# A change to a kernel

A Trainium2 kernel in Tile. Each change is traced through the code before it is run; then its result is given, and at the end why.

## The inputs

From the reference program:

~~~python
D_MODEL = 1024
BATCH = 1
SEQ = 1024
DEPTH = 1
PLE_DIM = 256
NORM_EPS = 1e-6
S5_WIDTH = 512
S5_GROUP = 16
S5_GROUPS = S5_WIDTH // S5_GROUP
S5_STATE = 64
S5_DT_MIN = 1e-3
S5_DT_MAX = 1e-1
LRU_WIDTH = 1280
LRU_HEADS = 10
LRU_HEAD_DIM = LRU_WIDTH // LRU_HEADS
LRU_C = 8.0
CONV_WIDTH = 4
IN_SPLITS = (
    S5_WIDTH,
    2 * S5_WIDTH,
    2 * S5_WIDTH + LRU_WIDTH,
    2 * S5_WIDTH + 2 * LRU_WIDTH,
    2 * S5_WIDTH + 2 * LRU_WIDTH + D_MODEL,
)
IN_COLS = 2 * S5_WIDTH + 2 * LRU_WIDTH + 2 * D_MODEL
kernel_name = 'hybrid_s5_rglru_gated_parallel'
~~~

The reference program's inputs, by name, type and shape:

~~~text
x: float32 [1, 1024, 1024]
p: float32 [1, 1, 1024, 256]
g_pre: float32 [1, 1024]
w_in: float32 [1, 1024, 5632]
s5_a_re: float32 [1, 32, 64]
s5_a_im: float32 [1, 32, 64]
s5_log_dt: float32 [1, 32]
s5_b_re: float32 [1, 32, 64, 16]
s5_b_im: float32 [1, 32, 64, 16]
s5_c_re: float32 [1, 32, 16, 64]
s5_c_im: float32 [1, 32, 16, 64]
s5_d: float32 [1, 512]
w_glu: float32 [1, 512, 1024]
w_bs: float32 [1, 512, 1024]
conv_w: float32 [1, 4, 1280]
conv_b: float32 [1, 1280]
lru_w_a: float32 [1, 10, 128, 128]
lru_b_a: float32 [1, 1280]
lru_w_x: float32 [1, 10, 128, 128]
lru_b_x: float32 [1, 1280]
lru_lambda: float32 [1, 1280]
w_bl: float32 [1, 1280, 1024]
w_out: float32 [1, 1024, 1024]
g_post: float32 [1, 1024]
w_ple: float32 [1, 256, 1024]
w_ple_gate: float32 [1, 1024, 1024]
~~~

## The kernel

This version passes the check below. Parts that the changes do not touch are left out, as marked.

~~~python
import math
from contextlib import ExitStack
import concourse.bass as bass
import concourse.tile as tile
from concourse import mybir
from concourse._compat import with_exitstack
from concourse.masks import make_identity
F32 = mybir.dt.float32
F32R = mybir.dt.float32r
I32 = mybir.dt.int32
AF = mybir.ActivationFunctionType
ALU = mybir.AluOpType
PSUM = bass.MemoryType.PSUM
DRAM = bass.MemoryType.DRAM
P = 128
NT = 1024
HT = 512
ND = 8
NS = 4
NL = 10
EPS = 1e-6
MAGIC = 12582912.0
# ... lines 23 to 25 left out
TWO_PI = (6.28125, 0.0019340515136718750, 1.2552365660667419e-06, -4.6957524e-10)
CPAR = (("g_pre", 8), ("g_post", 8), ("lam", 10), ("b_a", 10), ("b_x", 10), ("conv_b", 10), ("conv_w", 40))
SPAR = (("a_re", 48), ("a_im", 48), ("log_dt", 48), ("d_skip", 32), ("b", 1024), ("c", 1024))
F_ROWS = (0, 1, 4, 2, 5, 3, 6, 7)
def weight_plan():
    blocks, quads = [], []
    def chunk(names):
        first = len(blocks)
        blocks.extend(names)
        return (first, len(names))
    def cut(c):
        for o in range(0, c[1], 4):
            quads.append(("plain", c, o, min(4, c[1] - o)))
    def col(name, m, ks):
        return [(name, k, m) for k in ks]
    def plain(names):
        for o in range(0, len(names), 8):
            cut(chunk(names[o:o + 8]))
    for m in range(0, ND, 2):
        plain(col("w_ple", m, range(2)) + col("w_ple", m + 1, range(2)))
    lo, hi = range(4), range(4, ND)
    plain(col("w_in", 0, lo) + col("w_in", 1, lo))
    plain(col("w_in", 2, lo) + col("w_in", 0, hi))
    plain(col("w_in", 1, hi) + col("w_in", 2, hi))
    plain(col("w_in", 3, range(ND)))
    for m in (*range(36, 44), *range(28, 36), 4, 5):
        plain(col("w_in", m, range(ND)))
    def gated(m, head):
        c = chunk(col("w_in", m, range(ND)))
        quads.append(("plain", c, 0, 4))
        if head >= 0:
            plain([("w_a", head, 0), ("w_x", head, 0)])
        quads.append(("plain", c, 4, 4))
    for m in range(NL):
        gated(8 + m, m - 1)
        plain(col("w_in", 18 + m, range(ND)))
    gated(6, NL - 1)
    plain(col("w_in", 7, range(ND)))
    hi2 = range(8, NL)
    for ks in (lo, hi2, hi):
        if ks is hi2:
            plain([b for m in range(0, ND, 2) for b in col("w_bl", m, hi2)])
            continue
        for m in (0, 4):
            plain(col("w_bl", m, ks) + col("w_bl", m + 2, ks))
    for j in range(NS):
        plain(col("w_glu", 4 + j, range(NS)) + col("w_glu", j, range(NS)))
    for m in range(0, ND, 2):
        c0, c1 = (chunk(col("w_bl", m + i, range(8))) for i in range(2))
        for part in ("O2", "S1", "P", "S3", "S4", "A22"):
            if part == "P":
                plain(col("w_bl", m, hi2) + col("w_bl", m + 1, hi2))
            else:
                quads.append((part, c0, c1, 4))
    for n in range(0, ND, 2):
        plain([b for d in F_ROWS[n:n + 2] for b in col("w_bs", d, range(NS))])
    def outs(m, ks):
        cut(chunk(col("w_out", m, ks) + col("w_out", m + 2, ks)))
    for m, ks in ((0, lo), (4, lo), (0, hi)):
        outs(m, ks)
    for m in range(0, ND, 2):
        c0, c1 = (chunk(col("w_out", m + i, range(ND))) for i in range(2))
        quads.extend((part, c0, c1, 4) for part in ("O2", "S3", "S1", "O4" if m else "S4"))
    for m, ks in ((1, hi), (5, hi), (4, hi)):
        outs(m, ks)
    cs = [chunk(col("w_ple_gate", m, range(ND))) for m in range(ND)]
    for h in range(2):
        if not h:
            for ks in (lo, hi):
                cut(chunk(col("w_ple_gate", 0, ks) + col("w_ple_gate", 1, ks)))
        for c in cs[0 if h else 2:]:
            cut(c)
    return blocks, quads
BLOCKS, QUADS = weight_plan()
FIRST = ("O2",)
def chunk_users():
    last, begun = {}, {}
    for i, q in enumerate(QUADS):
        for c in q[1:2] if q[0] == "plain" else q[1:3]:
            if q[0] in FIRST or q[0] == "plain" and q[2] == 0:
                begun[c] = i
            last[begun[c], c] = i
    return last
LAST = chunk_users()
class Weights:
    RING = 6
    RAW = 4
    BY_DMA = ("w_bs", "w_out", "w_ple_gate")
    def __init__(self, ctx, tc, src):
        self.nc = tc.nc
        self.src = src
        self.rawp = ctx.enter_context(tc.tile_pool(name="wraw", bufs=self.RAW))
        self.tmp = ctx.enter_context(tc.tile_pool(name="wtmp", bufs=1))
        self.ring = ctx.enter_context(tc.tile_pool(name="wring", bufs=self.RING))
# ... lines 120 to 128 left out
    def load(self, c):
        if c[1] == 2:
            t = self.tmp.tile([P, 2 * P], F32, tag="rawg", name=f"wraw{self.loads}")
        else:
            t = self.rawp.tile([P, 8 * P], F32, tag="raw", name=f"wraw{self.loads}")
        self.loads += 1
        self.nc.sync.dma_start(t[:, :c[1] * P], self.src[:, c[0] * P:(c[0] + c[1]) * P])
        return t
    def fetch(self, upto):
        while self.fetched <= min(upto, len(QUADS) - 1):
            q = QUADS[self.fetched]
            need = 2 if q[0] in FIRST else 1 if q[0] == "plain" and q[2] == 0 else 0
            small = need == 1 and q[1][1] == 2
            live = self.live[small] = [i for i in self.live[small] if i >= len(self.done) - len(self.owed)]
            if need + len(live) > (1 if small else self.RAW):
                return
            for c in q[1:1 + need]:
                live.append(LAST[self.fetched, c])
                self.raws[c] = self.load(c)
            self.fetched += 1
    def sum(self, upto):
        G = self.nc.gpsimd
        while len(self.ready) <= min(upto, len(QUADS) - 1):
            i = len(self.ready)
            self.fetch(i)
            q = QUADS[i]
            s = self.sums
            if q[0] == "O2" and len(self.done) < i:
                return
            def add(name, a, b, op, into=None):
                if into is None:
                    s[name] = self.tmp.tile([P, HT], F32, tag=name, name=f"w{name}_{i}")
                else:
                    s[name] = s[into]
                G.tensor_tensor(s[name], s[a], s[b], op)
            if q[0] == "plain":
                _, c, o, n = q
                self.ready.append((self.raws[c][:, o * P:(o + n) * P], n))
                continue
            if q[0] in FIRST:
                r0, r1 = (self.raws[c] for c in q[1:3])
                s.update(A11=r0[:, :HT], A12=r0[:, HT:], A21=r1[:, :HT], A22=r1[:, HT:])
            if q[0] == "O2":
                self.lows(i)
                add("S1", "A21", "A22", ALU.add)
                add("S2", "S1", "A11", ALU.subtract)
            if q[0] in ("S4", "O4"):
                add("S4", "A12", "S2", ALU.subtract, "S2")
            if q[0] == "S3":
                add("S3", "A11", "A21", ALU.subtract, "A21")
            self.ready.append((s[q[0].replace("O", "S")], 4))
    def make(self, upto):
        nc = self.nc
        while len(self.done) <= min(upto, len(QUADS) - 1):
            i = len(self.done)
            self.sum(i)
            src, n = self.ready[i]
            t = self.ring.tile([P, 2, 4, P], F32R, tag="q", name=f"wq{i}")
            hi = t[:, 0].rearrange("p b m -> p (b m)")[:, :n * P]
            lo = t[:, 1].rearrange("p b m -> p (b m)")[:, :n * P]
            nc.scalar.activation(hi, src, AF.Copy)
            q = QUADS[i]
            if q[0] == "plain" and BLOCKS[q[1][0]][0] in self.BY_DMA and i < len(QUADS) - 2 * ND:
                nc.scalar.activation(lo, src, AF.Copy, scale=-1.0)
                nc.gpsimd.dma_start(lo.bitcast(F32), src, accum_op=ALU.add)
            else:
                self.owed.append((i, lo, src, hi))
            self.done.append(t)
    def lows(self, upto):
        while self.owed and self.owed[0][0] <= upto:
            _, lo, src, hi = self.owed.pop(0)
            self.nc.vector.tensor_tensor(lo, src, hi.bitcast(F32), ALU.subtract)
    def next(self):
        self.make(self.pos)
        self.lows(self.pos)
        t = self.done[self.pos]
        n = QUADS[self.pos][3]
        self.pos += 1
        return [(t[:, 0, b, :], t[:, 1, b, :]) for b in range(n)]
    def ahead(self, held=1):
        n = self.pos + self.RING - 1 - held
        self.make(n)
        self.lows(n - 1)
        self.fetch(n + 8)
        self.sum(n + 2)
# ... lines 214 to 224 left out
):
    nc = tc.nc
    V, S, G, T = nc.vector, nc.scalar, nc.gpsimd, nc.tensor
    const = ctx.enter_context(tc.tile_pool(name="const", bufs=1))
    dram = ctx.enter_context(tc.tile_pool(name="dram", bufs=1, space=DRAM))
    px = ctx.enter_context(tc.tile_pool(name="px", bufs=2, space=PSUM))
    wide_ctx = ExitStack()
    pw2 = wide_ctx.enter_context(tc.tile_pool(name="pw2", bufs=3, space=PSUM))
    W = Weights(ctx, tc, w)
    pages = ctx.enter_context(tc.tile_pool(name="pages", bufs=1))
    page_pool = {i: pages for i in range(14)}
    def page(i, name, dt=F32R):
        return page_pool[i].tile([P, 2 * NT], dt, tag=f"pg{i}", name=name)
    ple_d = dram.tile([ND, P, NT], F32, name="ple_d")
    sgl_d = dram.tile([ND, P, NT], F32, name="sgl_d")
    sgs_d = dram.tile([ND, P, NT], F32, name="sgs_d")
    sil_d = dram.tile([NS, P, NT], F32, name="sil_d")
    ms_d = dram.tile([ND, P, NT], F32, name="ms_d")
    u_d = dram.tile([NS, 8, 16, 8, P], F32, name="u_d")
    y_d = dram.tile([NS, 8, 8, 16, P], F32, name="y_d")
    pt_d = dram.tile([2, 8, 32 * P], F32, name="pt_d")
    def cst(shape, name, value=None, dt=F32):
        t = const.tile(shape, dt, name=name)
        if value is not None:
            V.memset(t, value)
        return t
# ... lines 251 to 265 left out
    HALF = [slice(0, HT), slice(HT, NT)]
    def split(hi, lo, src, eng=None):
        S.activation(hi, src, AF.Copy)
        (eng or V).tensor_tensor(lo, src, hi.bitcast(F32), ALU.subtract)
    def three(ps, wb, xb, start, stop, more=False, xl_last=False):
        (wh, wl), (xh, xl) = wb, xb
        T.matmul(ps, wh, xh, start=start, stop=False, skip_group_check=more)
        for a, b in ((wl, xh), (wh, xl)) if xl_last else ((wh, xl), (wl, xh)):
            T.matmul(ps, a, b, start=False, stop=stop and a is (wh if xl_last else wl), skip_group_check=more)
    def wide(name):
        return pw2.tile([P, NT], F32, tag="pw2", name=name)
    def bank(name):
        return pp.tile([P, HT], F32, tag="pp", name=name)
    bg = []
    def tick():
        for g in list(bg):
            if next(g, bg) is bg:
                bg.remove(g)
    def drain():
        while bg:
            tick()
    def plain(nk, rhs, name, halves=(0, 1), wblocks=None):
        ps = {h: bank(f"ps_{name}_{h}") for h in halves}
        k = 0
        while k < nk:
            if wblocks is None:
                W.ahead()
            for wb in (wblocks or W.next()):
                for h in halves:
                    three(ps[h], wb, rhs(k, h), k == 0, k == nk - 1)
                k += 1
            if wblocks is None:
                tick()
        return ps
    def two(nk, rhs, name, pre=lambda k: None, ps=None):
# ... lines 301 to 315 left out
        return ps
    def rows(rhs, name, nk=ND, between=lambda q: False):
        ps = wide(f"ps_{name}")
        k, held = 0, 1
# ... lines 320 to 329 left out
    def tok_rstd(v, ssqs, n, name, res, diag):
        nch = n // P
        ps = px.tile([P, HT], F32, tag="px", name=f"pst_{name}")
# ... lines 333 to 349 left out
        for h in range(n // HT):
            pb = px.tile([P, HT], F32, tag="px", name=f"psb_{name}_{h}")
# ... lines 352 to 354 left out
        yield
    def pexp(take, src, n):
        x0, kf, q, e, m1 = (take(n) for _ in range(5))
        si = take(n).bitcast(I32)
# ... lines 359 to 386 left out
    def weave(*gens):
        gens = list(gens)
        while gens:
            for g in list(gens):
                if next(g, weave) is weave:
                    gens.remove(g)
            yield
    def quarter(t):
        return t.rearrange("p (k n) -> p k n", n=HT)
    tc.swap_default_side()
    edge = ctx.enter_context(tc.tile_pool(name="edge", bufs=1))
    edge.tile([P, 120], F32, name="edge")
    s5x = ExitStack()
    sk = s5x.enter_context(tc.tile_pool(name="sk", bufs=1))
    pctx = ExitStack()
    prob = pctx.enter_context(tc.tile_pool(name="prob", bufs=1))
    pro = pctx.enter_context(tc.tile_pool(name="pro", bufs=1))
    x_half = [pool.tile([P, 4, NT], F32, name=f"xt{i}") for i, pool in enumerate((pro, prob))]
    def xt(k, s=slice(0, NT)):
        return x_half[k // 4][:, k % 4, s]
    def two_rows(i, name, dt=F32):
        return page(i, name, dt).rearrange("p (k n) -> p k n", k=2)
# ... lines 409 to 414 left out
    NPAR = sum(n for _, n in SPAR)
    NPT = NPAR - 2048
    pt = scratch[:, :NPT]
    braw = page(7, "braw", F32)
    ET = mybir.EngineType
    ctx.enter_context(tc.manual_schedule(engines={ET.PE, ET.DVE, ET.Activation, ET.Pool}))
    sgn = sk.tile([P, 1], F32, name="sgn")
    bb = sk.tile([P, 512], F32, name="bb")
    d_skip = sk.tile([16, 32], F32, name="d_skip")
    r8 = sk.tile([P, 16], F32, name="r8")
    sinp = sk.tile([P, 160], F32, name="sinp")
    cosp = sk.tile([P, 160], F32, name="cosp")
    pw = sk.tile([P, 2, 9, 32], F32, name="pw")
    toep = sk.tile([P, 4, P], F32, name="toep")
    tq = sk.tile([P, 4, 32], F32, name="tq")
# ... lines 430 to 432 left out
    warm = px.tile([P, HT], F32, tag="px", name="warm")
    for _ in range(8):
        T.matmul(warm[:, :P], ones, ones, start=True, stop=True)
    def load_x(ks):
        for k in ks:
            nc.sync.dma_start(xt(k), x[k * P:(k + 1) * P, :])
# ... lines 439 to 451 left out
    def weights(upto):
        W.make(upto)
        W.lows(upto)
# ... lines 455 to 462 left out
    def g32(t):
        return t.rearrange("p (g c) -> p g c", g=32)
    pw_r, pw_i = pw[:, 0], pw[:, 1]
    bb_1 = g32(bb)
    def s5_params():
        used = [NPT]
        def take(n):
            used[0] += n
            assert used[0] <= 2 * NT
            return scratch[:, used[0] - n:used[0]]
# ... lines 473 to 480 left out
        ex1, _ = yield from pexp(take, ex_in, 58)
# ... lines 482 to 507 left out
        def magnitude():
            mg_in = take(48)
            V.tensor_tensor(mg_in, pv["a_re"], dt, ALU.mult)
            yield
            V.tensor_scalar(mg_in[:, 32:48], mg_in[:, 32:48], 8.0, None, ALU.mult)
            yield
            ex2.extend((yield from pexp(take, mg_in, 48)))
# ... lines 515 to 530 left out
        S.activation(sn, ph, AF.Sin, scale=0.5)
        S.activation(cs, ph, AF.Sin, scale=-0.5, bias=halfpi)
# ... lines 533 to 574 left out
        G.tensor_tensor(zi, zi, den, ALU.mult)
        def wide(t, sign):
            if sign:
                s_ = take(32)
                G.tensor_tensor(s_, t, sgn.to_broadcast([P, 32]), ALU.mult)
                t = s_
            return t.unsqueeze(2).to_broadcast([P, 32, 16])
# ... lines 582 to 586 left out
        def powers_zoh():
            V.tensor_tensor(pz[:, 0], rv, z_r, ALU.mult)
            V.tensor_tensor(pt_[:, 0], iv, z_i, ALU.mult)
            V.tensor_tensor(pz[:, 0], pz[:, 0], pt_[:, 0], ALU.subtract)
            V.tensor_tensor(pz[:, 1], rv, z_i, ALU.mult)
            V.tensor_tensor(pt_[:, 1], iv, z_r, ALU.mult)
            V.tensor_tensor(pz[:, 1], pz[:, 1], pt_[:, 1], ALU.add)
            V.tensor_tensor(pz[:, 1], pz[:, 1], sgn.unsqueeze(2).to_broadcast([P, 8, 32]), ALU.mult)
# ... lines 595 to 601 left out
    turned = []
    def turn():
        pzt = turned[1]
        ps = px.tile([P, HT], F32, tag="px", name="pwT")
        for n in range(4):
            T.transpose(ps[:, n * P:(n + 1) * P], pzt[:, n * P:(n + 1) * P], ident)
        pzs = pzt[:, 1024:1536]
        S.activation(pzs, ps, AF.Copy)
        nc.sync.dma_start(pt_d.rearrange("r (h q) (g n) -> (q g) (r h) n", h=2, n=P),
                          pzs.rearrange("p (m n) -> p m n", n=P))
    prep = s5_params()
    def prep_all(n):
        for i, _ in enumerate(prep):
            if i % n == n - 1:
                yield
    adds = []
    def square(k):
        sq = sqs[k % 2][:, k // 2 % 2] if k else ssq
        if k in (1, 3):
            (V if k == 1 else G).tensor_tensor(sq, xt(k), xt(k), ALU.mult)
        else:
            S.activation(sq, xt(k), AF.Square)
        if k:
            adds.append(sq)
    def add_squares(left):
        while len(adds) > left:
            V.tensor_tensor(ssq, ssq, adds.pop(0), ALU.add)
    rb = []
    ssqs = [ssq]
    stats = tok_rstd(pro.tile([P, 4 * ND], F32, name="rs_pre"), ssqs, NT, "pre", rb, sdp[:, 1])
    hq = {}
    def hplain(k, h):
        hi, lo = hq[f"B{1 + k // 4}{1 + h}"]
        return hi[:, k % 4, :], lo[:, k % 4, :]
    def h_hi(k):
        for h in range(2):
            xs = xt(k, HALF[h])
            V.scalar_tensor_tensor(xs, xs, gpre[:, k:k + 1], rb[h], ALU.mult, ALU.mult)
            S.activation(hplain(k, h)[0], xs, AF.Copy)
    def h_lo(k):
        for h in range(2):
            hi, lo = hplain(k, h)
            (G if h and k else V).tensor_tensor(lo, xt(k, HALF[h]), hi.bitcast(F32), ALU.subtract)
    def h_pages(names):
        for n, i0 in names:
            hq[n] = [quarter(page(i0 + j, f"h{n}{j}")) for j in range(2)]
    rows_ps = []
    def evict(m):
        sb = ple_sb[m // 2][:, m % 2]
        S.activation(sb, rows_ps[m], AF.Copy)
        nc.sync.dma_start(ple_d[m], sb)
    A, E, Q = square, evict, weights
    plan = {0: ((A, 0), (A, 1)),
# ... lines 655 to 661 left out
    for m in range(ND):
        if m % 2 == 0:
            wb = W.next()
        ps = wide(f"ps_ple{m}")
        rows_ps.append(ps)
        for k in range(2):
# ... lines 668 to 690 left out
    def u_half(m, h, ps, up):
        up = up.rearrange("p (j k) -> p j k", j=8)
        S.activation(up.rearrange("p j k -> p k j"), ps.rearrange("p (k j) -> p k j", j=8), AF.Copy)
        nc.sync.dma_start(u_d[m].rearrange("g c j k -> (g c) j k")[:, :, 64 * h:64 * h + 64], up)
# ... lines 695 to 697 left out
    def u_col(t, k, wb):
        for h in range(2):
            three(us[t][:, HALF[h]], wb[k % 4], hplain(k, h), k == 0, k == ND - 1)
# ... lines 701 to 716 left out
    for t in range(3):
        wb = W.next()
# ... lines 719 to 723 left out
        for h in range(2):
            up = ups[:, 2 * t + h, :] if t < 2 else pro.tile([P, HT], F32, tag=f"up{h}", name=f"up{h}")
            u_half(t, h, us[t][:, HALF[h]], up)
    pctx.close()
    ev = s5x.enter_context(tc.tile_pool(name="ev", bufs=2))
    wk = s5x.enter_context(tc.tile_pool(name="wk", bufs=1))
    cc = wk.tile([P, 2, 512], F32, tag="cc", name="cc")
# ... lines 731 to 735 left out
    e_tab = {}
    def s5_ladders():
        t = page(6, "etab", F32)
        e1 = t[:, :512].rearrange("p (r i n) -> p r i n", r=2, i=16)
        e2 = t[:, 512:768].rearrange("p (r i n) -> p r i n", r=2, i=16)
        tm = t[:, 768:1024].rearrange("p (r i n) -> p r i n", r=2, i=16)
        e_tab[1], e_tab[2] = e1, e2
        for e, m0, steps in ((e1, 1, 4), (e2, 5, 3)):
            V.memset(e[:, 0, :, 0:1], 1.0)
            V.memset(e[:, 1, :, 0:1], 0.0)
            for m in range(steps):
                n = 1 << m
                er, ei = (v[:, m0 + m, :].unsqueeze(1).unsqueeze(3).to_broadcast([P, 2, 16, n]) for v in (cosv, sinv))
                src, dst, t_ = e[:, :, :, 0:n], e[:, :, :, n:2 * n], tm[:, :, :, :n]
                V.tensor_tensor(dst, src, er, ALU.mult)
                V.tensor_tensor(t_, src, ei, ALU.mult)
                V.tensor_tensor(dst[:, 0], dst[:, 0], t_[:, 1], ALU.subtract)
                V.tensor_tensor(dst[:, 1], dst[:, 1], t_[:, 0], ALU.add)
                if m % 2:
                    yield
    def s5_table(hb):
        tt = wk.tile([P, 2, 2, P], F32, tag="tt", name=f"tt{hb}", bufs=2)
        s5["tt", hb] = tt
        sb = wk.tile([P, 2, 2, P], F32, tag="sb", name=f"sb{hb}")
        for i in range(2):
            e1 = e_tab[1][:, :, 2 * hb + i].unsqueeze(2).to_broadcast([P, 2, 8, 16])
            e2 = e_tab[2][:, :, 2 * hb + i]
            for r, t in ((0, tt), (1, sb)):
                V.tensor_tensor(t[:, :, i].rearrange("p r (a b) -> p r a b", b=16),
                                e2[:, r].unsqueeze(1).unsqueeze(3).to_broadcast([P, 2, 8, 16]), e1, ALU.mult)
            yield
        V.tensor_tensor(tt[:, 0], tt[:, 0], sb[:, 1], ALU.subtract)
        V.tensor_tensor(tt[:, 1], tt[:, 1], sb[:, 0], ALU.add)
        yield
    wload = {}
    def s5_load(hb):
        if hb > 7:
            return
        t = page(2 + hb % 2, f"wn{hb}", F32).rearrange("p (s r n) -> p s r n", s=2, r=2)
        for r in range(2):
            nc.sync.dma_start(t[:, 0, r],
                              pt_d[r, :, HT * hb:HT * hb + HT].unsqueeze(0).to_broadcast([16, 8, HT]))
        nc.sync.dma_start(
            t[:, 1].rearrange("p r n -> p (r n)"),
            sbt[:, NT * hb:NT * hb + NT].unsqueeze(1).to_broadcast([16, 8, NT]))
        U = wk.tile([P, 4, P], F32, tag="U", name=f"U{hb}", bufs=2)
        nc.sync.dma_start(U, u_d[hb // 2][4 * (hb % 2):4 * (hb % 2) + 4].rearrange("g c j k -> (c j) g k"))
        wload[hb] = t, U
    def powers(t, hb, sl):
        return t[:, sl, 4 * hb:4 * hb + 4].rearrange("p d g -> p g d").unsqueeze(3)
    def s5_out_weights(hb):
        if hb == 0:
            G.tensor_tensor(cc[:, 0], cc[:, 0], sgn.to_broadcast([P, 512]), ALU.mult)
        ca = wk.tile([P, 4, 9, 16], F32, tag="ca", name=f"ca{hb}", bufs=2)
        s5["ca", hb] = ca
        t9 = wk.tile([P, 576], F32, tag="kt", name=f"t9_{hb}").rearrange("p (g d c) -> p g d c", g=4, d=9)
        pr, pi = (powers(t, hb, slice(0, 9)).to_broadcast([P, 4, 9, 16]) for t in (pw_r, pw_i))
        c1, c2 = (t[:, 4 * hb:4 * hb + 4, :].unsqueeze(2).to_broadcast([P, 4, 9, 16]) for t in (c_1, c_2))
        G.tensor_tensor(ca, pr, c1, ALU.mult)
        G.tensor_tensor(t9, pi, c2, ALU.mult)
        G.tensor_tensor(ca, ca, t9, ALU.subtract)
    def s5_main(hb, table, before):
        b, i0, g0 = hb // 2, 2 * hb, 4 * (hb % 2)
        ta = wk.tile([P, 2, 2, P], F32, tag="ta", name=f"ta{hb}")
        tb = wk.tile([P, 2, 2, P], F32, tag="tb", name=f"tb{hb}")
        tt = s5["tt", hb]
        ca = s5["ca", hb]
        wn, U = wload.pop(hb)
        V.tensor_tensor(wn[:, 0], wn[:, 0], wn[:, 1], ALU.mult)
        win = wn[:, 0, 0].rearrange("p (g n) -> p g n", g=4)
        V.tensor_tensor(wn[:, 0, 0], wn[:, 0, 0], wn[:, 0, 1], ALU.subtract)
        dd = wk.tile([16, 4, 16], F32, tag="dd", name=f"dd{hb}")
        G.tensor_tensor(
            dd, ident[:16, :16].unsqueeze(1).to_broadcast([16, 4, 16]),
            d_skip[:, 4 * hb:4 * hb + 4].unsqueeze(2).to_broadcast([16, 4, 16]), ALU.mult)
        yield
        before()
        s5_load(hb + 1)
        yield
        kt = wk.tile([P, 576], F32, tag="kt", name=f"kt{hb}")[:16, :HT].rearrange("p (g m) -> p g m", g=4)
        ps = px.tile([P, HT], F32, tag="px", name=f"pkt{hb}")
        for g in range(4):
            T.matmul(ps[32 * g:32 * g + 16, :P], bb_1[:, 4 * hb + g, :],
                     ca[:, g, 0:8, :].rearrange("p d c -> p (d c)"), start=True, stop=True, tile_position=(0, 32 * g))
        for g in range(4):
            S.activation(kt[:, g, :], ps[32 * g:32 * g + 16, :P], AF.Copy)
        V.tensor_tensor(kt[:, :, 0:16], kt[:, :, 0:16], dd, ALU.add)
        for j in range(8):
            nc.sync.dma_start(toep[j::8, :, 16 * j:P], kt[:, :, 0:P - 16 * j])
        yield
        pin = px.tile([P, 2, 2, P], F32, tag="px", name=f"pin{hb}")
        for g in range(4):
            T.matmul(pin[:, g // 2, g % 2, :], win[:, g, :], U[:, g, :], start=True, stop=True)
        next(table, None)
        yield
        pq = wk.tile([P, 4, P], F32, tag="pq", name=f"pq{hb}").rearrange("p (r i) n -> p r i n", r=2)
        for g2 in range(2):
            for r in range(2):
                S.activation(pq[64 * g2:64 * g2 + 64, r], pin[64 * r:64 * r + 64, :, g2, :], AF.Copy)
        q = wk.tile([P, 2, 2, P], F32, tag="q", name=f"q{hb}")
        cosb = tt[:, 0].unsqueeze(1).to_broadcast([P, 2, 2, P])
# ... lines 837 to 839 left out
        V.tensor_tensor(q[:, 0], ta[:, 0], tb[:, 1], ALU.add)
        V.tensor_tensor(q[:, 1], ta[:, 1], tb[:, 0], ALU.subtract)
        if hb < 7:
            s5_out_weights(hb + 1)
        yield
        for r in range(2):
            for i in range(2):
                V.tensor_tensor_scan(q[:, r, i], r8[:, i0 + i:i0 + i + 1].to_broadcast([P, P]), q[:, r, i], 0.0,
                                     ALU.mult, ALU.add)
        next(table, None)
        e = P - 1
        V.tensor_tensor(ta, q, cosb, ALU.mult)
# ... lines 852 to 854 left out
        for g2 in range(2):
            s = slice(64 * g2, 64 * g2 + 64)
            V.tensor_tensor(q[:64, :, g2, 1:], ta[s, 0, :, :e], tb[s, 1, :, :e], ALU.subtract)
            V.tensor_tensor(q[64:, :, g2, 1:], ta[s, 1, :, :e], tb[s, 0, :, :e], ALU.add)
        next(table, None)
        yield
        def finish():
            for _ in table:
                pass
            ysb = wk.tile([P, 4, P], F32, tag="ysb", name=f"ysb{hb}")
            ps = px.tile([P, HT], F32, tag="px", name=f"py{hb}")
            for g in range(4):
                o_ = ps[:, g * P:(g + 1) * P]
                T.matmul(o_, toep[:, g, :], U[:, g, :], start=True, stop=False)
                T.matmul(o_, ca[:, g, 1:9, :].rearrange("p d c -> p (d c)"), q[:, g // 2, g % 2, :],
                         start=False, stop=True)
            S.activation(ysb.rearrange("p g k -> p (g k)"), ps, AF.Gelu_apprx_tanh)
            for g in range(4):
                nc.sync.dma_start(y_d[b][:, g0 + g], ysb[:, g])
        return finish
    def s5_all():
        for _ in prep:
            yield
        for _ in range(3):
            yield
        yield from s5_ladders()
        turned[0]()
        yield
        yield
        turn()
        yield
        s5_load(0)
        yield from s5_table(0)
        s5_out_weights(0)
        before = lambda: None
        for hb in range(8):
            before = yield from s5_main(hb, s5_table(hb + 1) if hb < 7 else iter(()), before)
        yield
        before()
    def light(wm, dst, silu, tile, **kw):
        ps = rows(hplain, f"L{wm}", **kw)
        t = tile(f"sg_{wm}")
        S.activation(t, ps, AF.Sigmoid)
        if silu:
            V.tensor_tensor(t, t, ps, ALU.mult)
        if dst is not None:
            nc.sync.dma_start(dst, t)
        return t
    def ev_tile(name):
        return ev.tile([P, NT], F32, tag="c", name=name)
    u3 = rows(hplain, "u3")
    def u_last():
        up = ev_tile("up3")
        for h in range(2):
            u_half(3, h, u3[:, HALF[h]], up[:, HALF[h]])
        yield
    bg.append(u_last())
    bg.append(s5_all())
    for m in range(ND):
        light(36 + m, sgl_d[m], False, ev_tile)
    for m in range(ND):
        light(28 + m, sgs_d[m], False, ev_tile)
    for m in range(2):
        light(4 + m, sil_d[m], True, ev_tile)
    drain()
    s5x.close()
    lctx = ExitStack()
    l1 = lctx.enter_context(tc.tile_pool(name="l1", bufs=1))
    yl, yl_raw = {}, {}
    yr = []
    def yrow(k):
        if k % 2 == 0:
            yr.append(page(6 + k // 2, f"yr{k // 2}", F32).rearrange("p (k n) -> p k n", k=2))
        return yr[k // 2][:, k % 2]
    bops = {}
    def bop(name, i, j):
        bops[name] = [quarter(page(n, f"b{name}{n}")) for n in (i, j)]
    bop("B11", 2, 3)
    def bq(q, k):
        return yr[(k + 4 * (q // 20)) // 2][:, k % 2, HALF[q % 10 - 1]]
    def bsplit(name, k, src):
        hi, lo = bops[name]
        split(hi[:, k, :], lo[:, k, :], src)
    def lru_head(m):
        w_ = [conv_w[:, 4 * m + j:4 * m + j + 1] for j in range(4)]
        c = l1.tile([P, NT], F32, tag="c", name=f"c{m}", bufs=2)
        g = l1.tile([P, NT], F32, tag="g", name=f"g{m}", bufs=2)
        r, i, ta, sq = (l1.tile([P, NT], F32, tag=n, name=f"{n}{m}") for n in ("r", "i", "ta", "sq"))
        chl = l1.tile([P, 2, NT], F32R, tag="chl", name=f"chl{m}")
        def conv(ps):
            S.activation(c, ps, AF.Identity, scale=w_[3], bias=conv_b[:, m:m + 1])
            for d in (1, 2, 3):
                V.scalar_tensor_tensor(c[:, d:], ps[:, :NT - d], w_[3 - d], c[:, d:], ALU.mult, ALU.add)
        def early():
            yield
            for h in range(2):
                split(chl[:, 0, HALF[h]], chl[:, 1, HALF[h]], c[:, HALF[h]])
        def gate(ps):
            S.activation(sq, ps, AF.Sigmoid)
            V.tensor_tensor(g, sq, ps, ALU.mult)
        held = []
        def gates(h):
            if h == 0:
                held.extend(W.next())
            for t, b, bias in ((r, held[0], b_a), (i, held[1], b_x)):
                ps = px.tile([P, HT], F32, tag="px", name=f"pg{m}{h}")
                three(ps, b, (chl[:, 0, HALF[h]], chl[:, 1, HALF[h]]), True, True)
                S.activation(t[:, HALF[h]], ps, AF.Sigmoid, bias=bias[:, m:m + 1])
            if h == 1:
                bg.append(late())
            return h == 0
        def late():
# ... lines 967 to 977 left out
            t = yrow(m) if m < 8 else l1.tile([P, NT], F32, tag=f"yr{m}", name=f"yr{m}")
# ... lines 979 to 996 left out
    def gel_load():
        for i in range(2):
            gel.append(page(10 + i, f"gel{i}", F32).rearrange("p (b n) -> p b n", b=2))
        for b in range(NS):
            nc.sync.dma_start(gel[b // 2][:, b % 2].rearrange("p (j k) -> p j k", j=8),
                              y_d[b].rearrange("j g c k -> (g c) j k"))
    light(6, sil_d[2], True, lambda name: l1.tile([P, NT], F32, tag="c", name=name, bufs=2), between=between)
    sil3 = light(7, None, True, lambda name: l1.tile([P, 2, NT], F32R, tag="chl", name=name).bitcast(F32)[:, 0])
# ... lines 1005 to 1012 left out
    pp = ctx.enter_context(tc.tile_pool(name="pp", bufs=6, space=PSUM))
    rp = ctx.enter_context(tc.tile_pool(name="rp", bufs=1))
    page_pool.update({i: rp for i in (14, 15, 16, 17, 18)})
    h2 = ctx.enter_context(tc.tile_pool(name="h2", bufs=1))
    geo = []
    def gel_build():
        for _ in range(3):
            yield
        for b in range(NS):
            t = page(12 + b, f"geo{b}").rearrange("p (s n) -> p s n", s=2)
            geo.append(t)
            S.activation(t[:, 0], gel[b // 2][:, b % 2], AF.Copy)
            yield
            V.tensor_tensor(t[:, 1], gel[b // 2][:, b % 2], t[:, 0].bitcast(F32), ALU.subtract)
            yield
    def bprod(ps, name, start):
        W.ahead()
        hi, lo = bops[name]
        for k, wb in enumerate(W.next()):
            three(ps, wb, (hi[:, k, :], lo[:, k, :]), start and k == 0, k == 3, not start)
    def btail(ps, wb, h, start):
        for k, w_ in zip((8, 9), wb):
            three(ps, w_, (yl[k][:, 0, HALF[h]], yl[k][:, 1, HALF[h]]), start and k == 8, k == 9, not start)
    def brow(d, h, gt, ps):
        V.tensor_tensor(gt, gt, ps, ALU.mult)
        nc.sync.dma_start(ms_d[d][:, HALF[h]], gt)
    def b21_ops():
        bop("B21", 0, 1)
        for k in range(4):
            bsplit("B21", k, bq(21, k))
            if k % 2:
                yield
# ... lines 1045 to 1047 left out
    xs = [px.tile([P, HT], F32, tag="px", name=f"bX{p}") if p < 2 else bank(f"bX{p}") for p in range(4)]
    gts = []
    for p_ in range(4):
# ... lines 1051 to 1053 left out
        if p_ < 2:
            gts.append(h2.tile([P, NT], F32, tag=f"g{p_}", name=f"bg{p_}"))
# ... lines 1056 to 1059 left out
        wb = W.next()
# ... lines 1061 to 1063 left out
    for p_ in range(4):
# ... lines 1065 to 1070 left out
    def t_ops():
        for k in range(4):
            t = btmp[:, k % 2, :]
            V.tensor_tensor(t, bq(22, k), bq(11, k), ALU.subtract)
            bsplit("T2", k, t)
            yield
            V.tensor_tensor(bq(21, k), bq(21, k), t, ALU.subtract)
            yield
        for k in range(4):
            bsplit("T1", k, bq(11, k))
            yield
    ysf = [page(10 + i, f"ysf{i}", F32).rearrange("p (k n) -> p k n", k=2) for i in range(2)]
    def ysr(j):
        return ysf[j // 2][:, j % 2]
# ... lines 1085 to 1089 left out
    def ger(k, h):
        return geo[k][:, 0, HALF[h]], geo[k][:, 1, HALF[h]]
    def brows(rhs, name, nk):
        ps = [bank(f"ps_{name}{h}") for h in range(2)]
        for k in range(nk):
            if k % 4 == 0:
                W.ahead()
                wb = W.next()
            for h in range(2):
                three(ps[h], wb[k % 4], rhs(k, h), k == 0, k == nk - 1)
            if k % 2:
                tick()
        return ps
    def by_slot(t, h):
        return t.rearrange("p (k j) -> p j k", j=8)[:, 4 * h:4 * h + 4]
    def slots(ps):
        return ps.rearrange("p (j k) -> p j k", j=4)
    for j in range(NS):
        t, y = et[:, j % 2], ysr(j)
        for h, ps in enumerate(brows(ger, f"eb{j}", NS)):
            S.activation(by_slot(t, h), slots(ps), AF.Sigmoid)
        V.tensor_tensor(t, t, y, ALU.mult)
        for h, ps in enumerate(brows(ger, f"ea{j}", NS)):
# ... lines 1113 to 1115 left out
    def late_ops():
        for name, i, j, q in (("T3", 12, 13, 12), ("B22", 14, 15, 22), ("T4", 0, 1, 21)):
            bop(name, i, j)
            for k in range(4):
                bsplit(name, k, bq(q, k))
            yield
        yield
        for j in range(NS):
            ys.append(page(PG[(16, 17, 18, 0)[j]], f"ys{j}").rearrange("p (s n) -> p s n", s=2))
            for h in range(2):
                split(ys[j][:, 0, HALF[h]], ys[j][:, 1, HALF[h]], ysr(j)[:, HALF[h]])
                yield
    PG = (9, 18, 11, 2, 3, 16, 17, 4, 5, 12, 13, 10, 14, 15, 0, 1, 6, 7, 8)
# ... lines 1129 to 1133 left out
    def sgs_load():
        n = len(gls)
        if n < ND:
            g = gsp[n // 2 % 2][:, n % 2]
            nc.sync.dma_start(g, sgs_d[F_ROWS[n]])
            gls.append(g)
    def bmul(ps, name, held=1):
        W.ahead(held)
        hi, lo = bops[name]
        for k, b in enumerate(W.next()):
            three(ps, b, (hi[:, k, :], lo[:, k, :]), False, k == 3, True)
    for p_ in range(4):
        m, u = 2 * p_, bu[:, p_, :]
        ga = h2.tile([P, NT], F32, tag="g0", name=f"ga{p_}")
        gb = h2.tile([P, NT], F32, tag="g1", name=f"gb{p_}")
# ... lines 1149 to 1154 left out
        z, w_, v = (bank(f"b{n}{p_}") for n in "ZWV")
# ... lines 1156 to 1163 left out
        wb = W.next()
# ... lines 1165 to 1181 left out
    def quads8(idx, name):
        t = [[quarter(page(idx[2 * s + q], f"{name}{s}{q}")) for q in range(2)] for s in range(2)]
        return lambda s, k: t[s][k // 4][:, k % 4, :]
    mgt = []
    def mgrow(d):
        return mgt[d // 2][:, d % 2]
    def mg(q, k):
        return mgrow(k + 4 * (q // 20))[:, HALF[q % 10 - 1]]
    mop = {}
    def op(name, i):
        mop[name] = [quarter(page(PG[i + s], f"m{name}{s}")) for s in range(2)]
    def lagged(lo, src, hi):
        S.activation(hi, src, AF.Copy)
        late.append((lo, src, hi))
        flush(1)
    def flush(n=0):
        while len(late) > n:
            lo, src, hi = late.pop(0)
            V.tensor_tensor(lo, src, hi.bitcast(F32), ALU.subtract)
    def op_split(name, k, src):
        lagged(mop[name][1][:, k, :], src, mop[name][0][:, k, :])
    op("B11", 7)
# ... lines 1204 to 1209 left out
    def t_raw(k):
        q11, q12, q22, t = mg(11, k), mg(12, k), mg(22, k), tmp[:, k % 2, :]
        V.tensor_tensor(q11, q12, q11, ALU.subtract)
        V.tensor_tensor(t, q22, q11, ALU.subtract)
        op_split("T2", k, t)
        V.tensor_tensor(q12, q22, q12, ALU.subtract)
        op_split("T3", k, q12)
        V.tensor_tensor(mg(21, k), mg(21, k), t, ALU.subtract)
        flush()
    def ysr_(k, h):
        return ys[k][:, 0, HALF[h]], ys[k][:, 1, HALF[h]]
    def ms_load(n):
        if n < ND:
            msr[n] = h2.tile([P, NT], F32, tag=f"g{n % 2}", name=f"msr{n}")
            nc.sync.dma_start(msr[n], ms_d[F_ROWS[n]])
    def t_row(k):
        yield
        t_raw(k)
    def b11_row(k):
        for _ in range(4):
            yield
        op_split("B11", k, mg(11, k))
        flush()
# ... lines 1233 to 1235 left out
        for h, ps in enumerate(brows(ysr_, f"F{d}", NS)):
# ... lines 1237 to 1250 left out
    def x1(k, h):
        return x1p[k // 2][:, k % 2, HALF[h]]
    def t1_ops():
        op("T1", 16)
        for k in range(4):
            if k == 3:
                yield
                yield
            op_split("T1", k, mg(11, k))
            if k:
                flush()
                yield
    def b22_ops():
        op("B22", 7)
        for k in range(4):
            op_split("B22", k, mg(22, k))
            if k % 2:
                flush()
                yield
    def last_op():
        op("T4", 12)
        for k in range(4):
            op_split("T4", k, mg(21, k))
            if k % 2:
                yield
        flush()
        for i in (3, 4, 5, 6):
            x1p.append(page(PG[i], f"x1{i}", F32).rearrange("p (k n) -> p k n", k=2))
        for k in range(ND):
            nc.sync.dma_start(x1p[k // 2][:, k % 2], x[k * P:(k + 1) * P, :])
    mix = {1: [None] * 2, 0: [None] * 2}
    sq, ssq = ([t[:, HALF[i]] for i in range(2)] for t in (
        h2.tile([P, NT], F32, tag=f"g{j}", name=n) for j, n in enumerate(("sq", "ssq"))))
    counts, pending = [0, 0], [[], []]
    def mixt(row, h):
        if mix[h][row // 4] is None:
            mix[h][row // 4] = quarter(page(PG[((0, 2), (18, 11))[h][row // 4]], f"mix{h}{row // 4}", F32))
        return mix[h][row // 4][:, row % 4, :]
    def square(h, src):
        n = counts[h]
        counts[h] += 1
        if n == 0:
            S.activation(ssq[h], src, AF.Square)
        else:
            add_square(h)
            S.activation(sq[n % 2], src, AF.Square)
            pending[h].append(sq[n % 2])
    def add_square(h):
        for t in pending[h]:
            V.tensor_tensor(ssq[h], ssq[h], t, ALU.add)
        pending[h].clear()
    def product(ps, name, start, then=lambda: None):
        W.ahead()
        hi, lo = mop[name]
        for k, wb in enumerate(W.next()):
            three(ps, wb, (hi[:, k, :], lo[:, k, :]), start and k == 0, k == 3, not start)
        then()
        tick()
    def first_ops():
        t_raw(3)
        yield
        yield from t1_ops()
    bg.append(first_ops())
    xs = [bank(f"oX{p}") for p in range(4)]
    for p_ in range(4):
        def keep():
            S.activation(mixt(2 * p_, 1), xs[p_], AF.Copy)
            if p_ > 1:
                S.activation(mixt(2 * p_, 0), xs[p_], AF.Copy)
        product(xs[p_], "B11", True, keep)
    bg.append(b22_ops())
    for p_ in range(2):
# ... lines 1323 to 1326 left out
    for p_ in range(4):
        u, c21, c22 = mixt(2 * p_, 1), mixt(2 * p_ + 1, 0), mixt(2 * p_ + 1, 1)
        ps = bank(f"oY{p_}")
# ... lines 1330 to 1333 left out
        ps = bank(f"oZ{p_}")
        product(ps, "T3", True)
        V.tensor_tensor(c21, u, ps, ALU.add)
        ps = bank(f"oW{p_}")
# ... lines 1338 to 1341 left out
        ps = bank(f"oV{p_}")
# ... lines 1343 to 1360 left out
        for _ in st:
# ... lines 1362 to 1373 left out
        def rhs(k, _):
            return hl(0, k), hl(1, k)
# ... lines 1376 to 1389 left out
            def finish(ps, cs):
                S.activation(sb[:, cs], ps, AF.Sigmoid)
                V.tensor_tensor(sb[:, cs], sb[:, cs], pl[:, cs], ALU.mult)
                V.tensor_tensor(sb[:, cs], sb[:, cs], x1(m, h)[:, cs], ALU.add)
                nc.sync.dma_start(out[m * P:(m + 1) * P, h * HT + cs.start:h * HT + cs.stop], sb[:, cs])
# ... lines 1395 to 1417 left out
        c, ps = mixt(row, 0), bank(f"oV{row}")
# ... lines 1419 to 1427 left out
def kernel(**inputs):
# ... lines 1429 to 1432 left out
    def cols(v):
        return v.reshape(-1, P).T
    blocks = []
# ... lines 1436 to 1440 left out
    def states(v):
        return np.concatenate([np.tile(v.T, (2, 1)), v.reshape(16, P).T], axis=1)
    def stacked(re, im):
        def rows(t):
            return t.transpose(1, 0, 2).reshape(64, 512)
        return np.concatenate([np.concatenate([rows(t) for t in (re, im)]),
                               np.concatenate([rows(t) for t in (im, re)])], axis=1)
    v = {
# ... lines 1449 to 1458 left out
        "d_skip": np.tile(a["s5_d"][0].reshape(32, 16).T, (8, 1)),
# ... lines 1460 to 1475 left out
    aps = [
        nc.dram_tensor(n, t.shape, mybir.dt.from_np(t.dtype), kind="ExternalInput").ap()
        for n, t in arrays.items()
    ]
    aps.append(nc.dram_tensor("out_t", (NT, NT), F32, kind="ExternalOutput").ap())
# ... lines 1481 to 1485 left out
~~~

## The check

Each version is built for the chip and then run in the instruction-level simulator with its race detector on. The run must end, and the outputs must be finite and agree with the reference within bounds. A version can fail by a data race, a semaphore race, a deadlock, NaN or inf, wrong values, a read of memory that it has not written, or a refusal by the build. The simulator fills memory that was never written with NaN and refuses most reads of bytes that still belong to an earlier tile. Tile gives a tile its slot at its first write; tiles of one tag take their slots in the order in which the code first writes them, while other ready work may be reordered; a deadlock over slots is found when the kernel is built.

## Change 1, to the kernel above

~~~diff
--- before.py
+++ after.py
@@ -27,8 +27,9 @@
 CPAR = (("g_pre", 8), ("g_post", 8), ("lam", 10), ("b_a", 10), ("b_x", 10), ("conv_b", 10), ("conv_w", 40))
 SPAR = (("a_re", 48), ("a_im", 48), ("log_dt", 48), ("d_skip", 32), ("b", 1024), ("c", 1024))
 F_ROWS = (0, 1, 4, 2, 5, 3, 6, 7)
+PAIRS = (30, 32, 34)
 def weight_plan():
-    blocks, quads = [], []
+    blocks, quads, light = [], [], set()
     def chunk(names):
         first = len(blocks)
         blocks.extend(names)
@@ -48,8 +49,16 @@
     plain(col("w_in", 2, lo) + col("w_in", 0, hi))
     plain(col("w_in", 1, hi) + col("w_in", 2, hi))
     plain(col("w_in", 3, range(ND)))
-    for m in (*range(36, 44), *range(28, 36), 4, 5):
+    for m in (4, 5, *range(36, 44), *range(28, PAIRS[0])):
         plain(col("w_in", m, range(ND)))
+    for m in PAIRS:
+        c = chunk(col("w_in", m, range(ND)))
+        light.add(c)
+        cut(c)
+    for m in PAIRS:
+        c0, c1 = (chunk(col("w_in", m + i, range(ND))) for i in range(2))
+        light.add(c0)
+        quads.extend((part, c0, c1, 4) for part in ("O2", "S1", "S3", "S4", "A22"))
     def gated(m, head):
         c = chunk(col("w_in", m, range(ND)))
         quads.append(("plain", c, 0, 4))
@@ -95,8 +104,8 @@
                 cut(chunk(col("w_ple_gate", 0, ks) + col("w_ple_gate", 1, ks)))
         for c in cs[0 if h else 2:]:
             cut(c)
-    return blocks, quads
-BLOCKS, QUADS = weight_plan()
+    return blocks, quads, light
+BLOCKS, QUADS, LIGHT = weight_plan()
 FIRST = ("O2",)
 def chunk_users():
     last, begun = {}, {}
@@ -153,6 +162,7 @@
             self.fetch(i)
             q = QUADS[i]
             s = self.sums
+            light = q[1] in LIGHT
             if q[0] == "O2" and len(self.done) < i:
                 return
             def add(name, a, b, op, into=None):
@@ -160,7 +170,7 @@
                     s[name] = self.tmp.tile([P, HT], F32, tag=name, name=f"w{name}_{i}")
                 else:
                     s[name] = s[into]
-                G.tensor_tensor(s[name], s[a], s[b], op)
+                (self.nc.vector if light else G).tensor_tensor(s[name], s[a], s[b], op)
             if q[0] == "plain":
                 _, c, o, n = q
                 self.ready.append((self.raws[c][:, o * P:(o + n) * P], n))
@@ -173,7 +183,7 @@
                 add("S1", "A21", "A22", ALU.add)
                 add("S2", "S1", "A11", ALU.subtract)
             if q[0] in ("S4", "O4"):
-                add("S4", "A12", "S2", ALU.subtract, "S2")
+                add("S4", "A12", "S2", ALU.subtract, "A12" if light else "S2")
             if q[0] == "S3":
                 add("S3", "A11", "A21", ALU.subtract, "A21")
             self.ready.append((s[q[0].replace("O", "S")], 4))
@@ -188,7 +198,8 @@
             lo = t[:, 1].rearrange("p b m -> p (b m)")[:, :n * P]
             nc.scalar.activation(hi, src, AF.Copy)
             q = QUADS[i]
-            if q[0] == "plain" and BLOCKS[q[1][0]][0] in self.BY_DMA and i < len(QUADS) - 2 * ND:
+            if q[0] in ("plain", "A22") and (q[1] in LIGHT or BLOCKS[q[1][0]][0] in self.BY_DMA
+                                             and i < len(QUADS) - 2 * ND):
                 nc.scalar.activation(lo, src, AF.Copy, scale=-1.0)
                 nc.gpsimd.dma_start(lo.bitcast(F32), src, accum_op=ALU.add)
             else:
@@ -243,6 +254,7 @@
     u_d = dram.tile([NS, 8, 16, 8, P], F32, name="u_d")
     y_d = dram.tile([NS, 8, 8, 16, P], F32, name="y_d")
     pt_d = dram.tile([2, 8, 32 * P], F32, name="pt_d")
+    h_d = dram.tile([ND, P, NT], F32, name="h_d")
     def cst(shape, name, value=None, dt=F32):
         t = const.tile(shape, dt, name=name)
         if value is not None:
@@ -642,6 +654,7 @@
         for h in range(2):
             hi, lo = hplain(k, h)
             (G if h and k else V).tensor_tensor(lo, xt(k, HALF[h]), hi.bitcast(F32), ALU.subtract)
+        nc.sync.dma_start(h_d[k], xt(k))
     def h_pages(names):
         for n, i0 in names:
             hq[n] = [quarter(page(i0 + j, f"h{n}{j}")) for j in range(2)]
@@ -808,24 +821,26 @@
         G.tensor_tensor(
             dd, ident[:16, :16].unsqueeze(1).to_broadcast([16, 4, 16]),
             d_skip[:, 4 * hb:4 * hb + 4].unsqueeze(2).to_broadcast([16, 4, 16]), ALU.mult)
-        yield
         before()
         s5_load(hb + 1)
+        if hb == 7:
+            h_load(2, "B22")
         yield
         kt = wk.tile([P, 576], F32, tag="kt", name=f"kt{hb}")[:16, :HT].rearrange("p (g m) -> p g m", g=4)
         ps = px.tile([P, HT], F32, tag="px", name=f"pkt{hb}")
         for g in range(4):
             T.matmul(ps[32 * g:32 * g + 16, :P], bb_1[:, 4 * hb + g, :],
                      ca[:, g, 0:8, :].rearrange("p d c -> p (d c)"), start=True, stop=True, tile_position=(0, 32 * g))
+        pin = px.tile([P, 2, 2, P], F32, tag="px", name=f"pin{hb}")
+        for g in range(4):
+            T.matmul(pin[:, g // 2, g % 2, :], win[:, g, :], U[:, g, :], start=True, stop=True)
         for g in range(4):
             S.activation(kt[:, g, :], ps[32 * g:32 * g + 16, :P], AF.Copy)
         V.tensor_tensor(kt[:, :, 0:16], kt[:, :, 0:16], dd, ALU.add)
         for j in range(8):
             nc.sync.dma_start(toep[j::8, :, 16 * j:P], kt[:, :, 0:P - 16 * j])
-        yield
-        pin = px.tile([P, 2, 2, P], F32, tag="px", name=f"pin{hb}")
-        for g in range(4):
-            T.matmul(pin[:, g // 2, g % 2, :], win[:, g, :], U[:, g, :], start=True, stop=True)
+        if hb == 7:
+            h_load(6, "B21")
         next(table, None)
         yield
         pq = wk.tile([P, 4, P], F32, tag="pq", name=f"pq{hb}").rearrange("p (r i) n -> p r i n", r=2)
@@ -875,15 +890,15 @@
     def s5_all():
         for _ in prep:
             yield
-        for _ in range(3):
-            yield
+        yield
+        turned[0]()
+        yield
+        turn()
+        yield
+        s5_load(0)
+        h_load(7, "B12")
         yield from s5_ladders()
-        turned[0]()
-        yield
-        yield
-        turn()
-        yield
-        s5_load(0)
+        h_load(8, "B11")
         yield from s5_table(0)
         s5_out_weights(0)
         before = lambda: None
@@ -908,16 +923,95 @@
         for h in range(2):
             u_half(3, h, u3[:, HALF[h]], up[:, HALF[h]])
         yield
+    hf = {}
+    def h_load(i, n):
+        hf[n] = quarter(page(i, f"f{n}", F32))
+        for k in range(4):
+            nc.sync.dma_start(hf[n][:, k], h_d[4 * (n[1] == "2") + k][:, HALF[n[2] == "2"]])
     bg.append(u_last())
     bg.append(s5_all())
+    for m in range(2):
+        light(4 + m, sil_d[m], True, ev_tile)
     for m in range(ND):
         light(36 + m, sgl_d[m], False, ev_tile)
-    for m in range(ND):
+    for m in range(PAIRS[0] - 28):
         light(28 + m, sgs_d[m], False, ev_tile)
-    for m in range(2):
-        light(4 + m, sil_d[m], True, ev_tile)
     drain()
     s5x.close()
+    gctx = ExitStack()
+    gp = gctx.enter_context(tc.tile_pool(name="gp", bufs=1))
+    page_pool.update({i: gp for i in (14, 15, 16, 17)})
+    lop = {"T2": [3, 14], "T1": [15, 16], "T3": [17, 2], "T4": [7, 8]}
+    lf = {"T1": hf["B12"], "T2": hf["B22"], "T3": hf["B11"], "T4": hf["B21"]}
+    def lpage(n, i):
+        lop[n][i] = quarter(page(lop[n][i], f"l{n}{i}"))
+    def t_high(n, k):
+        S.activation(lop[n][0][:, k, :], lf[n][:, k], AF.Copy)
+    def t_build():
+        for n in ("T2", "T1", "T3"):
+            lpage(n, 0)
+        lpage("T2", 1)
+        lpage("T1", 1)
+        for n, a, b in (("T1", "T1", "T3"), ("T2", "T2", "T1"), ("T3", "T2", "T3"), ("T4", "T4", "T2")):
+            for k in range(4):
+                V.tensor_tensor(lf[n][:, k], lf[a][:, k], lf[b][:, k], ALU.subtract)
+                if n != "T4":
+                    t_high(n, k)
+                if k % 2:
+                    yield
+        for n, m, i in (("T2", "T3", 1), ("T1", "T4", 0), ("T3", "T4", 1), ("T4", None, 0)):
+            for k in range(4):
+                V.tensor_tensor(lop[n][1][:, k, :], lf[n][:, k], lop[n][0][:, k, :].bitcast(F32), ALU.subtract)
+                if m and k == 3:
+                    lpage(m, i)
+                if k % 2:
+                    yield
+            if n == "T1":
+                for k in range(4):
+                    t_high("T4", k)
+    def lprod(ps, op, start):
+        W.ahead()
+        for k, wb in enumerate(W.next()):
+            three(ps, wb, (op[0][:, k, :], op[1][:, k, :]), start and k == 0, k == 3, not start)
+    def gate_out(m, h, t, src):
+        S.activation(t, src, AF.Sigmoid)
+        nc.sync.dma_start(sgs_d[m - 28][:, HALF[h]], t)
+    bg.append(t_build())
+    lu = quarter(page(9, "lu", F32))
+    for p_, m in enumerate(PAIRS):
+        x_ = wide(f"lX{p_}")[:, HALF[0]]
+        o = gp.tile([P, NT], F32, tag="c", name=f"lo{p_}", bufs=2)[:, HALF[0]]
+        lprod(x_, hq["B11"], True)
+        S.activation(lu[:, p_], x_, AF.Copy)
+        tick()
+        tick()
+        lprod(x_, hq["B21"], False)
+        gate_out(m, 0, o, x_)
+        tick()
+        tick()
+    for p_, m in enumerate(PAIRS):
+        z, w_ = (v[:, HALF[i]] for v in (wide(f"lZ{p_}"),) for i in range(2))
+        c = gp.tile([P, NT], F32, tag="c", name=f"lc{p_}", bufs=2)
+        gb, o = (c[:, HALF[i]] for i in range(2))
+        u = lu[:, p_]
+        lprod(z, lop["T2"], True)
+        V.tensor_tensor(z, z, u, ALU.add)
+        S.activation(u, z, AF.Copy)
+        tick()
+        lprod(w_, lop["T1"], True)
+        S.activation(gb, w_, AF.Copy)
+        V.tensor_tensor(w_, w_, u, ALU.add)
+        tick()
+        lprod(z, lop["T3"], False)
+        V.tensor_tensor(gb, gb, z, ALU.add)
+        gate_out(m + 1, 1, gb, gb)
+        tick()
+        lprod(w_, hq["B22"], False)
+        gate_out(m, 1, u, w_)
+        lprod(z, lop["T4"], False)
+        gate_out(m + 1, 0, o, z)
+    drain()
+    gctx.close()
     lctx = ExitStack()
     l1 = lctx.enter_context(tc.tile_pool(name="l1", bufs=1))
     yl, yl_raw = {}, {}
~~~

### Trace

1. Hunks in order.
 - `PAIRS`, `weight_plan`: rows 4, 5 move ahead of 36..43. Rows 30, 32, 34 get a plain chunk of two quads each, then five quads "O2","S1","S3","S4","A22" per pair; such chunks enter `LIGHT`.
 - `sum`: light sums go to VectorE, and light S4 lands in A12 (raw tile) instead of the S2 tile.
 - `make`: light plain and A22 quads get their low part by accumulating DMA.
 - `h_d`: new DRAM tile, written in `h_lo`.
 - `s5_main`: one yield removed, the `pin` matmuls moved before the `kt` evictions, `h_load(2,"B22")` and `h_load(6,"B21")` at hb 7.
 - `s5_all`: `turn` moved before the ladders; `h_load` into pages 7 and 8.
 - New stage after `s5x.close()`: pool `gp`, pages 14..17, tag "c" with bufs=2, generator `t_build`, products through halves of `wide` tiles.

2. Weight plan. X quads of row m are `w_in` k 0..3 (A11) and 4..7 (A12). They are consumed by `lprod(x_, hq["B11"], True)` and `lprod(x_, hq["B21"], False)`, giving C11. The pair order S2, S1, S3, S4, A22 matches the products T2, T1, T3, B22, T4. The counts agree: 3·2 + 3·5 quads against 6 + 15 `lprod` calls.

3. Sums. O2 emits S1 = A21+A22 and S2 = S1−A11 into tmp tiles. S3 = A11−A21 overwrites A21 after S1 has read it. S4 = A12−S2 overwrites A12, which has no later reader. Could the next pair's S1 tile displace a source still owed? `if q[0] == "O2" and len(self.done) < i: return`, followed by `self.lows(i)`, emits every owed subtraction first. That ordering holds.

4. Raw slots. At the next pair's O2 at index i, the previous pair's last user is A22 at i−1, so it may still count as live: 2 + 2 = 4, and `need + len(live) > 4` is false. For the first pair the preceding quads are light plain ones with nothing owed. `self.raws` is filled in both cases.

5. Low part by DMA: `lo` = −src rounded to F32R, then src is added, leaving src − hi. The accumulate is issued from GpSimd, the engine the Trainium skill's DMA page requires for accumulation. A22 of `w_bl` is not in `BY_DMA`, so its route stays as it was.

6. `h_d`: `h_hi` scales `xt(k)` over both halves, and `h_lo` then stores it to `h_d[k]`. `h_load` picks k block and column half from the name: "B12" gives k 0..3 and half 1. Writer, name and shape [128,512] agree.

7. Page reuse by `h_load`. Page 2 last held wn6, whose final printed reader is the pin6 matmul, emitted before hb 7. Page 6 holds `e_tab`; table 7 is exhausted by hb 6's `finish`, called as `before()` ahead of `h_load(6,...)`. Page 7 held `braw`; its readers inside `s5_params` are left out, but `for _ in prep` exhausts that generator first. Page 8's earlier users are in unseen lines, which the verdict does not use.

8. `s5_main` with `pin` early: `pkt` and `pin` take the two `px` slots. `py` of the previous hb is emitted in `before()` and evicted by the Gelu before either needs its slot. Different PSUM tiles keep the evictions and matmuls in different banks. Nothing fails here.

9. Space in `gp`: 4 pages × 8 KiB + 2 × 4 KiB = 40 KiB. It is closed before `l1`, whose printed tiles alone (c 8, g 8, r/i/ta/sq 16, chl 8, yr8 and yr9 8) come to 48 KiB. It fits where `l1` fits.

10. Algebra. lf T1 = B12−B11; T2 = B22−T1; T3 = T2−B11 = B22−B12; T4 = B21−T2, the negated Winograd operand, so accumulating A22·T4 subtracts as required. z becomes P1+P6, then +P7, then +A22·T4 = C21. w_ becomes P5+U2, then +S4·B22 = C12. gb = P5+U3 = C22. The VectorE writes into z and w_ come after a starting matmul over the same columns, so the bits are set and later matmuls without start add, as the Trainium skill's PSUM page states.

11. Page turnover in `t_build`: T3's low part takes page 2 (T2 source) after T2's low part, T4's high part takes page 7 after T1's, and T4's low part takes page 8 after T3's. Each source's last read is emitted before the new page is named.

12. Is each operand complete before its product is emitted? `bg` holds only `t_build`, since `drain()` emptied it; `lprod`, `gate_out` and `W.ahead` as printed contain no tick. The first loop has 4 names × 2 yields: yields 1..8. The second loop gives T2 9, 10; T1 11, 12; T3 13, 14; T4 15, 16. One `tick()` advances to exactly one yield.

13. The X stage runs 4 ticks per pair, 12 in all, so T2 and T1 are complete (yields 10 and 12). Pair 0 then goes:
 - `lprod(z, lop["T2"], True)`: complete. Tick 13 emits T4's four high parts and T3's low k 0, 1.
 - `lprod(w_, lop["T1"], True)`: complete. Tick 14 emits T3's low k 2, 3 and names T4's low page.
 - `lprod(z, lop["T3"], False)`: complete. Tick 15 emits T4's low k 0, 1 and stops at yield 15.
 - `lprod(w_, hq["B22"], False)`: no tick follows.
 - `lprod(z, lop["T4"], False)`: runs k 0..3.

14. For k = 2 and 3, `three` issues `(wh, xl)` with xl = `lop["T4"][1][:, 2, :]` and then `[:, 3, :]`. Their only writer is `V.tensor_tensor(lop[n][1][:, k, :], ...)` at tick 16, which is pair 1's first tick. Could dependency tracking rescue the read? The write comes later in program order, so it is ordered after the read, not before it. Those columns (4 KiB per partition of page 8) are unwritten in this tile and still carry the earlier tile `fB11`.

15. Remaining: pair 1 and pair 2 see T4 whole after tick 16. The `sgs_d` rows 30..35 are each covered in both halves by `gate_out`. `lu` on page 9 is written per pair before it is read.

16. Weighing: the pair 0 T4 product reads two of four low blocks before any write, on every schedule, since program order fixes it. No earlier printed fault was found. The forecast is a refused read of bytes not written by that tile.

Verdict before the run: it reads memory that it has not written, or goes out of bounds (chance of passing: 4 in 100).

### Result

The version read memory that it had not written, or went out of bounds.

~~~text
RuntimeError: Attempt to read data for sbuf tensor lT41_2529 (id: 264) accessed memory that's potentially conflicting with
  - fB11_998 (line 248, id: 90)
~~~

## Trying a fix

Step 14 found it: `lT41` is T4's low page on page 8, and `fB11` is the earlier tile whose bytes blocks 2 and 3 still hold. Tick 16 must come before pair 0's T4 product; a tick after `gate_out(m, 1, u, w_)` supplies it.

~~~diff
--- before.py
+++ after.py
@@ -1009,4 +1009,5 @@
         lprod(w_, hq["B22"], False)
         gate_out(m, 1, u, w_)
+        tick()
         lprod(z, lop["T4"], False)
         gate_out(m + 1, 0, o, z)
~~~

Pair 0 now makes four ticks, 13 to 16, before its T4 product, so all four low blocks are written first in program order. Ticks of later pairs find `t_build` finished or the list empty. No tile, page or PSUM slot is added, and no page is named earlier. The operand signs and the quad order recount correctly. What remains is a fault after the first refused read, in the later pairs or in code left out. Chance of passing: 86 in 100.

The patched version passed the check.

The pass bears out the tick count in the simulator; the patched version was not run on a chip. The patch cures the fault: the second half of T4's low part is now emitted before pair 0 reads it. It gives up only leaving those subtractions to pair 1. A tick directly after `lprod(w_, hq["B22"], False)` would serve too. "find `t_build` finished" is false of pair 1's first tick: it resumes the generator from yield 16 and ends it.

## Why change 1 failed

The deciding rule is that Tile orders accesses to a tile as program order gives them: a write emitted after a read waits for that read and cannot supply it. The refusal comes from the message and the simulator's rule on bytes of an earlier tile; the count comes from the code. Nothing protected these lines before, because the change brought in the stage with its generator and its products.

On a chip. By the code the late blocks hold the full T3 values, B22−B12, and they would be multiplied in as low parts (not run).

The trace in hindsight. The forecast was right. Steps 12 to 14 decided it, and their count holds.

Step 1 is false in "such chunks enter `LIGHT`": the plain chunk and `c0` of each pair are added, 6 of 9 chunks; `c1` is not. It is also false in "one yield removed": the diff removes two from `s5_main`, one before `before()` and one before the old `pin` matmuls. Neither slip bears on the fault.

The message confirms step 11's page 8 turnover. The patched version leaves steps 2 to 6, 8 and 10 unrefuted in the simulator, which settles nothing about the chip. Step 7 rested partly on left-out readers of page 7, as it said.

To carry over. When a generator that builds an operand is advanced by ticks between products, count its yields against the ticks before the first product that reads the operand, for every block of it.
